# A change to a kernel

A Trainium2 kernel in Tile. Each change is traced through the code before it is run; then its result is given, and at the end why.

## The inputs

From the reference program:

~~~python
D_MODEL = 1024
BATCH = 1
SEQ = 256
DEPTH = 2
GRID_W = 64
CTX_LEN = 256
GLA_HEADS = 4
GLA_DK = 32
GLA_DV = 64
GLA_GATE_RANK = 16
GLA_TAU = 16.0
GLA_CHUNK = 64
HY_CH = 256
HY_ORDER = 2
HY_EMB = 33
HY_FILTER_HIDDEN = 64
HY_DECAY_TARGET = 1e-2
HY_FAST_DECAY = 0.3
HY_SLOW_DECAY = 1.5
SHORT_CONV = 3
MLA_HEADS = 8
MLA_Q_RANK = 256
MLA_KV_RANK = 128
MLA_NOPE = 64
MLA_ROPE = 32
MLA_V = 64
MLA_SCALE = (MLA_NOPE + MLA_ROPE) ** -0.5
ROPE_BASE = 10000.0
Q_BLOCK = 128
D_FF = 2816
N_EXPERTS = 8
TOP_K = 2
EXPERT_FF = 3584
D_MIX = GLA_HEADS * GLA_DV + HY_CH + MLA_HEADS * MLA_V
IN_SPLITS = (GLA_HEADS * GLA_DK, GLA_HEADS * GLA_DK, GLA_HEADS * GLA_DV, GLA_HEADS * GLA_DV,
             2 * GLA_GATE_RANK, 3 * HY_CH, MLA_Q_RANK, MLA_KV_RANK, MLA_ROPE)
IN_COLS = sum(IN_SPLITS)
F32 = jnp.float32
kernel_name = "hybrid_gla_hyena_mla_dit_block"
~~~

The reference program's inputs, by name, type and shape:

~~~text
x: float32 [1, 256, 1024]
c: float32 [1, 1024]
ctx: float32 [1, 256, 1024]
c_ctx: float32 [1024]
w_mod: float32 [2, 1024, 6144]
b_mod: float32 [2, 6144]
w_in: float32 [2, 1024, 1984]
gla_w_gate: float32 [2, 2, 16, 128]
gla_b_gate: float32 [2, 2, 128]
gla_norm_g: float32 [2, 64]
hy_conv_w: float32 [2, 3, 768]
hy_conv_b: float32 [2, 768]
hy_f_w1: float32 [2, 33, 64]
hy_f_b1: float32 [2, 64]
hy_f_freq1: float32 [2, 64]
hy_f_w2: float32 [2, 64, 64]
hy_f_b2: float32 [2, 64]
hy_f_freq2: float32 [2, 64]
hy_f_w3: float32 [2, 64, 1024]
hy_f_b3: float32 [2, 1024]
hy_skip: float32 [2, 2, 256]
hy_norm_g: float32 [2, 256]
mla_q_norm_g: float32 [2, 256]
mla_w_uq: float32 [2, 256, 768]
mla_kv_norm_g: float32 [2, 128]
mla_w_ukv: float32 [2, 128, 1024]
mla_norm_g: float32 [2, 512]
w_out: float32 [2, 1024, 1024]
ln_g: float32 [2, 2, 1024]
ln_b: float32 [2, 2, 1024]
ffn_w1: float32 [1, 1024, 2816]
ffn_w3: float32 [1, 1024, 2816]
ffn_w2: float32 [1, 2816, 1024]
moe_router: float32 [1, 1024, 8]
moe_w1: float32 [1, 8, 1024, 3584]
moe_w3: float32 [1, 8, 1024, 3584]
moe_w2: float32 [1, 8, 3584, 1024]
~~~

## The kernel

This version passes the check below. Parts that the changes do not touch are left out, as marked.

~~~python
import math
from contextlib import ExitStack
import numpy as np
import concourse.bass as bass
import concourse.tile as tile
from concourse import mybir
from concourse._compat import with_exitstack
F32 = mybir.dt.float32
F32R = mybir.dt.float32r
I32 = mybir.dt.int32
AF = mybir.ActivationFunctionType
ALU = mybir.AluOpType
AX = mybir.AxisListType
PSUM = bass.MemoryType.PSUM
P = 128
NGP = 40
NGB = 22
NMR = 3
NMP = 2
D = 1024
KC = 8
L = 256
C = 64
NL = 2
D_FF = 2816
NF = D_FF // P
NE = 8
E_FF = 3584
ALPHA = (2.0 * NL) ** 0.25
MLA_SCALE = 96 ** -0.5
INV2PI = float(np.float32(1.0 / (2.0 * math.pi)))
MAGIC = 12582912.0
# ... lines 33 to 35 left out
PI_LO = 3.1415925
R_CONV_W, R_CONV_B, R_SKIP, R_HYG, R_QNG, R_KVG, R_MLAG, R_GLAG, R_FF1, R_FB1, R_FF2, R_FB2, R_LNG, R_LNB, R_C, R_CC = (
    0, 18, 24, 28, 30, 32, 33, 37, 38, 39, 40, 41, 42, 58, 74, 82)
def shape_tables():
# ... lines 40 to 54 left out
    same = (i[:, None] // C) == (i[None, :] // C)
# ... lines 56 to 69 left out
    inv = 10000.0 ** (-np.arange(0, half, 2) / half)
# ... lines 71 to 77 left out
    t["k_rope"] = np.stack([np.tile(cs, (4, 1)), np.tile(sn, (4, 1))])
# ... lines 79 to 83 left out
    t["k_perm"] = np.tile(pm, (4, 1))
    tt = np.arange(L, dtype=np.float32) / np.float32(L - 1)
# ... lines 86 to 91 left out
    t["k_iota"] = np.tile(np.arange(256)[None, :], (P, 1)) * 1.0
# ... lines 93 to 113 left out
    hy = np.zeros((NL, 65, 1152), np.float32)
# ... lines 115 to 119 left out
    wg = np.zeros((NL, 33, 256), np.float32)
# ... lines 121 to 136 left out
def tile_backbone(ctx: ExitStack, tc: tile.TileContext, A: dict, out: bass.AP, dbg=None, upto=99):
    nc = tc.nc
    V, S, G, PE = nc.vector, nc.scalar, nc.gpsimd, nc.tensor
    cp = ctx.enter_context(tc.tile_pool(name="cp", bufs=1))
    rp = ctx.enter_context(tc.tile_pool(name="rp", bufs=4))
    sp = ctx.enter_context(tc.tile_pool(name="sp", bufs=4))
    wp = ctx.enter_context(tc.tile_pool(name="wp", bufs=4))
    es = ctx.enter_context(ExitStack())
    gp = es.enter_context(tc.tile_pool(name="gp", bufs=NGP, side="right"))
    es2 = ctx.enter_context(ExitStack())
    gb = es2.enter_context(tc.tile_pool(name="gb", bufs=NGB))
    pp = ctx.enter_context(tc.tile_pool(name="pp", bufs=4, space=PSUM))
    gcur = [gb]
    cnt = [0]
    def nm(s):
        cnt[0] += 1
        return f"{s}_{cnt[0]}"
    def bank(s, tag, shape=None, dt=F32):
        return pp.tile(shape or [P, 512], dt, name=nm(s), tag="p" + tag)
    def t2(s, shape=None, dt=F32):
        return gp.tile(shape or [P, 512], dt, name=nm(s), tag="t2")
    def tb2(s, shape=None, dt=F32):
        return gcur[0].tile(shape or [P, 512], dt, name=nm(s), tag="t2")
    def const(shape, s, dt=F32):
        return cp.tile(shape, dt, name=s, tag=s)
    def small(shape, s, dt=F32, bufs=4):
        return sp.tile(shape, dt, name=nm(s), tag=s, bufs=bufs)
    def act(o, i, f, bias=0.0, scale=1.0, **kw):
        S.activation(o, i, f, bias=bias, scale=scale, **kw)
    def cpy(o, i, eng="v"):
        if eng == "s":
            S.activation(o, i, AF.Copy)
        elif eng == "g":
            G.tensor_copy(o, i)
        else:
            V.tensor_copy(o, i)
    def tt(o, a, b, op, eng=None):
        (eng or V).tensor_tensor(out=o, in0=a, in1=b, op=op)
    def ts(o, a, s1, op0, s2=None, op1=None, eng=None):
        if op1 is None:
            (eng or V).tensor_scalar(o, a, s1, None, op0=op0)
        else:
            (eng or V).tensor_scalar(o, a, s1, s2, op0=op0, op1=op1)
    def stt(o, a, s, b, op0, op1):
        V.scalar_tensor_tensor(o, a, s, b, op0=op0, op1=op1)
    def mm(o, l, r, start=True, stop=True, **kw):
        PE.matmul(o, l, r, start=start, stop=stop, **kw)
    def dump(name, ap):
        if dbg is not None and name in dbg:
            nc.sync.dma_start(dbg[name], ap)
    def split(hi, lo, src, eng="s"):
        cpy(hi, src, eng)
        tt(lo, src, hi.bitcast(F32), ALU.subtract)
    def mm3(o, l, r, start, stop, **kw):
        lh, ll = l
        rh, rl = r
        mm(o, lh, rh, start, False, **kw)
        mm(o, lh, rl, False, False, **kw)
        mm(o, ll, rh, False, stop, **kw)
    def ap(t, off, dims):
        return bass.AP(tensor=t.tensor, offset=t.offset + off, ap=dims)
    def weave(main, *others):
        for _ in main:
            for g, n in others:
                for _ in range(n):
                    next(g, None)
    def drain(*gens):
        for g in gens:
            for _ in g:
                pass
    stk = []
    for l in range(NL):
        s = t2("stk", [P, P])
        nc.sync.dma_start(s, A["p_stk"][l])
        stk.append(s)
    cst = const([P, 936], "cst")
    nc.sync.dma_start(cst, A["k_cst"][:, 0:936])
    ident = cst[:, 0:128]
    cum = cst[:, 128:392].rearrange("p (d f) -> p d f", d=2)
    cmask = cst[:, 392:648].rearrange("p (d f) -> p d f", d=2)
# ... lines 217 to 219 left out
    for l in range(NL):
        ps = bank("colps", "a")
        PE.transpose(ps[:, :P], stk[l], ident)
        ct = const([P, P], f"colT{l}")
        cpy(ct, ps[:, :P])
        colT.append(ct)
    def col(l, r, n=1):
        return colT[l][:, r:r + n]
    ones = const([P, P], "ones")
    V.memset(ones, 1.0)
    eps6 = const([P, 1], "eps6")
    V.memset(eps6, 1e-6)
    lnsc = const([P, 1], "lnsc")
    V.memset(lnsc, math.log(MLA_SCALE))
    nhalf = const([P, 8], "nhalf")
    V.memset(nhalf, -0.5)
    def load_fwd(eng):
        r = [tb2("fwd") for _ in range(2)]
        for b in range(2):
            eng.dma_start(r[b], A["k_fwd"][P * b:P * b + P])
        return r
    def load_inv():
        r = [tb2("inv", [P, 2, 256]) for _ in range(2)]
        for b in range(2):
            nc.sync.dma_start(r[b], A["k_inv"][b])
        return r
    scol = const([P, KC, 32], "scol")
    V.memset(scol, 0.0)
    e = small([P, 16], "csil")
    act(e, col(0, R_C, 16), AF.Exp, scale=-1.0)
    ts(e, e, 1.0, ALU.add)
    V.reciprocal(e, e)
    for s in range(2):
        tt(scol[:, :, s], col(0, R_C + 8 * s, 8), e[:, 8 * s:8 * s + 8], ALU.mult)
    def wload(dst, src):
        nc.sync.dma_start(dst, src)
    def rawt(s, shape):
        return rp.tile(shape, F32, name=nm(s), tag="raw")
# ... lines 258 to 275 left out
        ps = bank("modT", "b", [P, 4, 4, 32])
# ... lines 277 to 280 left out
    def gemvs(*a):
        for l, r in a:
            yield from gemv(l, r)
    def mvec(l, j, s):
        return modT[l][j // 2][:, :, 2 * (j % 2):2 * (j % 2) + 2, s].rearrange("p q g -> p g q")
    def gate_rows(l, j, s, dst):
        for h in range(2):
            nc.sync.dma_start(dst[h], ap(grd[l, (j - 2) // 3, s, h], 0, [[0, P], [1, 512]]))
    spill = tc.dram_tile([NL, 2, P, 1280], F32, name="spill")
    frs = [const([P, 4], f"frs{l}") for l in range(NL)]
    def filter_loads(l):
        f12 = t2("f12")
        nc.sync.dma_start(f12[0:65, 0:128], A["p_hy"][l, :, 0:128])
        f3 = [t2("f3") for _ in range(2)]
        for o in range(2):
            nc.sync.dma_start(f3[o][0:65], A["p_hy"][l, :, 128 + 512 * o:640 + 512 * o])
        return f12[0:33, 0:64], f12[0:64, 64:128], f3
    def filters(l, fz, fw):
        fwd, zT, dec = fz
        f1, f2, f3 = fw
        def sine(ps, ff, fb, dst):
            w = t2("sine")
            a, k = w[0:64, 0:256], w[0:64, 256:512]
            ts(a, ps[0:64, 0:256], fb[0:64], ALU.add, ff[0:64], ALU.mult)
            ts(k, a, INV2PI, ALU.mult, MAGIC, ALU.add)
            ts(k, k, MAGIC, ALU.subtract)
            for c in (C1, C2, C3):
                stt(a, k, -c, a, ALU.mult, ALU.add)
            ts(a, a, PI_LO, ALU.min, -PI_LO, ALU.max)
            act(dst, a, AF.Sin)
        ps = bank("fl1", "a")
# ... lines 312 to 315 left out
        ps = bank("fl2", "a")
# ... lines 317 to 321 left out
        sqs = {}
# ... lines 323 to 341 left out
        for o in range(2):
# ... lines 343 to 371 left out
            yield
    def load_spec(l, o):
        fa, fb, fc = tb2("sfa", [P, 2, 256]), tb2("sfb", [P, 2, 256]), tb2("sfc")
        nc.sync.dma_start(fa.rearrange("p r c -> p (r c)"), spill[l, o, :, 0:512])
        nc.sync.dma_start(fb.rearrange("p r c -> p (r c)"), spill[l, o, :, 512:1024])
        nc.sync.dma_start(fc[:, 0:256], spill[l, o, :, 1024:1280])
        return fa, fb, fc[:, 0:256]
    def filter_consts(eng):
        fwd = load_fwd(eng)
        zT = t2("zT")[0:33, 0:256]
        eng.dma_start(zT, A["k_z"])
        dec = t2("dec", [P, 2, 256])
        eng.dma_start(dec, A["k_dec"])
        return fwd, zT, dec
    def w2split(shape):
        return (wp.tile(shape, F32R, name=nm("whi"), tag="whi"), wp.tile(shape, F32R, name=nm("wlo"), tag="wlo"))
    def wsplit(raw):
        hi, lo = w2split([P] + list(raw.shape[1:]))
        split(hi, lo, raw)
        return hi, lo
    def t4(s):
        return [t2(s), t2(s)]
    class HT:
        def __init__(self, n):
            self.hi = [None] * n
            self.lo = [None] * n
            self.raw = [None] * n
    def to_hT(h, s, xs, gcol, bcol, alloc, rawonly=False):
        sl = slice(L * s, L * s + L)
        for c2 in range(KC // 2):
            ps = bank("xT", "b", [P, 2, 256])
            raw = t2("hraw", [P, 2, 256])
            for i in range(2):
# ... lines 405 to 417 left out
                cpy(h.hi[c][:, sl], raw[:, i], "s")
                tt(h.lo[c][:, sl], raw[:, i], h.hi[c][:, sl].bitcast(F32), ALU.subtract)
        return h
    def modcols(l, js, jh, ns, lng=None, lnb=None):
        g = small([P, 2, KC], "mg")
        b = small([P, 2, KC], "mb")
        for s in range(ns):
            g4 = g[:, s].rearrange("p (g q) -> p g q", q=4)
            b4 = b[:, s].rearrange("p (g q) -> p g q", q=4)
            ts(g4, mvec(l, js, s), 1.0, ALU.add)
            if lng is None:
                cpy(b4, mvec(l, jh, s))
            else:
                tt(b[:, s], g[:, s], lnb, ALU.mult)
                tt(b4, b4, mvec(l, jh, s), ALU.add)
                tt(g[:, s], g[:, s], lng, ALU.mult)
        return g, b
    def wgroup(l, c0, n):
        raw = rawt("wi", [P, KC, n])
        wload(raw, A["w_in"][l, :, c0:c0 + n].rearrange("(c p) f -> p c f", p=P))
        return raw
    def feat(w, m, h, n0, n):
        ps = bank("pf", "b")
        for k in range(KC):
            mm3(ps[:m, :n], (w[0][:, k, :m], w[1][:, k, :m]),
                (h.hi[k][:, n0:n0 + n], h.lo[k][:, n0:n0 + n]), k == 0, k == KC - 1)
        return ps
    def tokm(raw, h, nb):
        pss = [bank("pt", "b", [P, 2, 256]) for _ in range(nb // 2)]
        for kh in range(2):
            w = wsplit(raw[:, 4 * kh:4 * kh + 4, :])
            for k in range(4):
                c = 4 * kh + k
                for b in range(nb):
                    mm3(pss[b // 2][:, b % 2], (h.hi[c][:, P * b:P * b + P], h.lo[c][:, P * b:P * b + P]),
                        (w[0][:, k], w[1][:, k]), c == 0 and b % 2 == 0, c == KC - 1, skip_group_check=True)
        return pss
    def rms_bcast(srcs, n, nfeat, lnscale=None):
        ps = bank("rms", "b")
        for i, sq in enumerate(srcs):
            mm(ps[:, :n], ones, sq[:, :n], i == 0, i == len(srcs) - 1)
        r = t2("rmsr")
        act(r[:, :n], ps[:, :n], AF.Ln, bias=eps6, scale=1.0 / nfeat)
        act(r[:, :n], r[:, :n], AF.Exp, scale=-0.5, bias=0.0 if lnscale is None else lnscale)
        return r
    class M:
        pass
    def mixer_parts(l, h):
        m = M()
        NQ = 4 if l == 0 else 2
        NT = P * NQ
        NS = NQ // 2
        m.yT = yT = HT(KC)
        half = {}
        def th(name, alloc, dt=F32):
            if NT == 512:
                return alloc(name, dt=dt)
            if name in half:
                return half.pop(name)[:, 256:512]
            half[name] = alloc(name, dt=dt)
            return half[name][:, 0:256]
        def put_y(c, raw):
            yT.hi[c] = th("yhi", t2, F32R)
            yT.lo[c] = th("ylo", t2, F32R)
            split(yT.hi[c], yT.lo[c], raw)
        def load_rope():
            rope = []
            for i in range(2):
                r = t2("rope")
                nc.sync.dma_start(r, A["k_rope"][i])
                rope.append(r)
            return rope
        def inproj():
            m.wg = t2("wg")[0:33, 0:256]
            nc.sync.dma_start(m.wg, A["p_wg"][l])
            raw = rawt("wi", [P, KC, 64])
            wload(raw, A["p_ak"][l].rearrange("(c p) f -> p c f", p=P))
            ps = feat(wsplit(raw), 64, h, 0, 512)
            m.alrT = t2("alrT")
            cpy(m.alrT[0:32], ps[0:32], "s")
            V.memset(m.alrT[32:33], 1.0)
            m.krT = t2("krT")
            cpy(m.krT[32:64], ps[32:64])
            yield
            raw = wgroup(l, 0, 256)
            qps = feat(wsplit(raw[:, :, 0:128]), P, h, 0, NT)
            m.qa = t2("qa")
            act(m.qa[:, :NT], qps[:, :NT], AF.Copy, scale=32 ** -0.5)
            kps = feat(wsplit(raw[:, :, 128:256]), P, h, 0, 512)
            m.ka = t2("ka")
            cpy(m.ka, kps, "s")
            yield
            m.va = [t2("va", [P, 2, 256]) for _ in range(2)]
            for i, ps in enumerate(tokm(wgroup(l, 256, 256), h, 4)):
                cpy(m.va[i], ps, "s")
            yield
            m.sga = [t2("sga", [P, 2, 256]) for _ in range(NQ // 2)]
            for i, ps in enumerate(tokm(wgroup(l, 512, 256), h, NQ)):
                act(m.sga[i], ps, AF.Silu)
            yield
            raw = wgroup(l, 1824, 128)
            ps = feat(wsplit(raw), P, h, 0, 512)
            m.ckvn = t2("ckv")
            cpy(m.ckvn, ps)
            sq = t2("sq")
            act(sq, ps, AF.Square)
            yield
            r = rms_bcast([sq], 512, 128)
            stt(m.ckvn, m.ckvn, col(l, R_KVG), r, ALU.mult, ALU.mult)
            raw = wgroup(l, 1568, 256)
            m.cq, sqs = [], []
            for j in range(2):
                ps = feat(wsplit(raw[:, :, P * j:P * j + P]), P, h, 0, NT)
                a = th("cq", t2)
                cpy(a, ps[:, :NT])
                b = th("sq", t2)
                act(b, ps[:, :NT], AF.Square)
                m.cq.append(a)
                sqs.append(b)
                yield
            r = rms_bcast(sqs, NT, 256, lnsc)
            for j in range(2):
                stt(m.cq[j], m.cq[j], col(l, R_QNG + j), r[:, :NT], ALU.mult, ALU.mult)
            m.uc = []
            for g in range(3):
                raw = wgroup(l, 800 + 256 * g, 256)
                for j in range(2):
                    ci = 2 * g + j
                    ps = feat(wsplit(raw[:, :, P * j:P * j + P]), P, h, 0, NT)
                    u = th("uc", tb2)
                    act(u, ps[:, :NT], AF.Identity, bias=col(l, R_CONV_B + ci), scale=col(l, R_CONV_W + 6 + ci))
                    u3 = u.rearrange("p (s t) -> p s t", t=L)
                    p3 = ps[:, :NT].rearrange("p (s t) -> p s t", t=L)
                    stt(u3[:, :, 1:L], p3[:, :, 0:L - 1], col(l, R_CONV_W + ci), u3[:, :, 1:L], ALU.mult, ALU.add)
                    stt(u3[:, :, 0:L - 1], p3[:, :, 1:L], col(l, R_CONV_W + 12 + ci), u3[:, :, 0:L - 1], ALU.mult, ALU.add)
                    m.uc.append(u)
                    yield
            dump(f"uc{l}", m.uc[0])
        def gla():
            la = []
            for i in range(2):
                zp = bank("zg", "a", [P, 2, 256])
                a = [t2("la", [P, 2, 256]), t2("lau", [P, 2, 256])]
                for j in range(2):
                    b = 2 * i + j
                    mm(zp[:, j], m.alrT[0:33, P * b:P * b + P], m.wg)
                u = a[1]
                act(u, zp, AF.Abs)
                act(u, u, AF.Exp, scale=-1.0)
                act(u, u, AF.Ln, bias=ones[:, 0:1])
                stt(a[0], zp, 0.0, u, ALU.min, ALU.subtract)
                la.append(a[0])
            yield
            order = ((4, 5, 6, 7, 0, 1, 2, 3), (7, 6, 5, 4, 3, 2, 1, 0))
            ops = [bank("oa", "b", [P, 2, 256]) for _ in range(NQ // 2)]
            fresh = [True] * (NQ // 2)
            def omm(b, rows, cols, lhsT, rhs, **kw):
                o = ops[b // 2][rows, b % 2, cols]
                mm(o, lhsT, rhs, fresh[b // 2], False, skip_group_check=True, **kw)
                fresh[b // 2] = False
            for d in range(2):
                bps = bank("bm", "a")
                xps = bank("gext", "a", [P, 4, 4])
                for b in range(4):
                    lad = la[b // 2][:, b % 2, P * d:P * d + P]
                    mm(bps[:, P * b:P * b + P], lad, cum[:, d, 0:P])
                    mm(xps[:, b], lad, cum[:, d, P:P + 4])
                qt, kt = t2("qt"), t2("kt")
                ex = small([P, 4, 4], "gex")
                act(kt, bps, AF.Exp, scale=-1.0)
                act(qt[:, :NT], bps[:, :NT], AF.Exp)
                act(ex, xps, AF.Exp)
                tt(kt, kt, m.ka, ALU.mult)
                tt(qt[:, :NT], qt[:, :NT], m.qa[:, :NT], ALU.mult)
# ... lines 592 to 619 left out
                for i, c in enumerate(od):
# ... lines 621 to 639 left out
                    e_ = ee[:, i:i + 1]
                    if prev is None:
                        ts(st, a_, e_, ALU.mult)
                    else:
                        tt(st, a_, prev, ALU.add)
                        ts(st, st, e_, ALU.mult)
                    prev = st
                    if od[i + 1] // 2 < NQ:
                        sbd = small([P, 256], "gsbd")
                        tt(sbd.rearrange("p (h e) -> p h e", e=64), st[:, None, :].to_broadcast([P, 4, 64]),
                           bd.rearrange("p (h e) -> p h e", e=64), ALU.mult, G)
                    if i % 2 == 1:
                        yield
                yield
            m.ya = []
            for i in range(NQ // 2):
                sq = t2("osq", [P, 2, 256])
                act(sq, ops[i], AF.Square)
                ss = small([P, 8], "gss")
                V.tensor_reduce(ss, sq.rearrange("p b (h e) -> p (b h) e", e=64), axis=AX.X, op=ALU.add)
                act(ss, ss, AF.Ln, bias=eps6, scale=1.0 / 64)
                act(ss, ss, AF.Exp, scale=-0.5)
                y = t2("ya", [P, 2, 256])
                tt(y, ops[i], m.sga[i], ALU.mult)
                y8 = y.rearrange("p b (h e) -> p (b h) e", e=64)
                tt(y8, y8, ss[:, :, None].to_broadcast([P, 8, 64]), ALU.mult)
                m.ya.append(y)
            dump(f"ya{l}", m.ya[0][:, 0])
            yield
            for c in range(2):
                ps = bank("yaT", "a")
                for b in range(NQ):
                    PE.transpose(ps[:, P * b:P * b + P], m.ya[b // 2][:, b % 2, P * c:P * c + P], ident)
                raw = t2("yar")
                act(raw[:, :NT], ps[:, :NT], AF.Copy, scale=col(l, R_GLAG))
                put_y(c, raw[:, :NT])
            yield
        def hyena():
            uc = m.uc
            fwd, inv = load_fwd(nc.sync), load_inv()
            cur = [uc[0], uc[1]]
            spec = load_spec(l, 0)
            for o in range(2):
                fa, fb, fc = spec
                ut = []
                for tb in range(2):
                    ps = bank("uT", "b")
                    for s in range(NS):
                        for cb in range(2):
                            PE.transpose(ps[:, 256 * s + P * cb:256 * s + P * cb + P],
                                         cur[cb][:, L * s + P * tb:L * s + P * tb + P], ident)
                    u = th("ut", tb2)
                    cpy(u, ps[:, :NT], "s")
                    ut.append(u)
                yield
                Y = [None] * 4
                for fbk in range(2):
                    ups = []
                    for base in (0, 256):
                        ps = bank("U", "b")
                        for tb in range(2):
                            mm(ps[:, :NT], fwd[tb][:, base + P * fbk:base + P * fbk + P], ut[tb], tb == 0, tb == 1)
                        ups.append(ps[:, :NT].rearrange("p (s c) -> p s c", c=256))
                    a_ = fa[:, fbk:fbk + 1].to_broadcast([P, NS, 256])
# ... lines 704 to 717 left out
                for cb in range(2):
# ... lines 719 to 722 left out
                    z = th("z", tb2)
                    ts(z, cur[cb], col(l, R_SKIP + 2 * o + cb), ALU.mult)
                    stt(z, ps[:, :NT], frs[l][:, 2 * o + cb:2 * o + cb + 1], z, ALU.mult, ALU.add)
                    tt(z, z, uc[2 + 2 * o + cb], ALU.mult, G)
                    new.append(z)
                    yield
                cur = new
            dump(f"hy{l}", cur[0])
            sqs = []
            for cb in range(2):
                b = th("hsq", tb2)
                act(b, cur[cb], AF.Square)
                sqs.append(b)
            r = rms_bcast(sqs, NT, 256)
            yield
            for cb in range(2):
                stt(cur[cb], cur[cb], col(l, R_HYG + cb), r[:, :NT], ALU.mult, ALU.mult)
                put_y(2 + cb, cur[cb])
            yield
        def mla():
            wm = [t2("wmla") for _ in range(5)]
            for i in range(5):
                nc.sync.dma_start(wm[i], A["p_mla"][l, :, 512 * i:512 * i + 512])
            wn = [wm[k].rearrange("p (h e) -> p h e", e=64) for k in range(2)]
            wr = wm[2].rearrange("p (k h e) -> p k h e", k=2, e=32)
            wk, wv = [w.rearrange("p (h e) -> p h e", e=64) for w in wm[3:5]]
            wt = t2("wt", [P, 2, 8, 2, 2, 8])
            wr6 = wr.rearrange("p k h (a b e) -> p k h a b e", a=2, b=2)
            for k in range(2):
                ts(wt[:, k, :, :, 0], wr6[:, k, :, :, 1], -1.0, ALU.mult, eng=G)
                G.tensor_copy(wt[:, k, :, :, 1], wr6[:, k, :, :, 0])
            rope = load_rope()
            kps = bank("krot", "a")
            mm(kps[32:64], perm[32:64, :], m.krT[32:64], tile_position=(32, 32))
            krr = t2("krr")
            tt(krr[32:64], kps[32:64], rope[1][32:64], ALU.mult)
            tt(m.krT[32:64], m.krT[32:64], rope[0][32:64], ALU.mult)
            tt(m.krT[32:64], m.krT[32:64], krr[32:64], ALU.add)
            yield
            vm = []
            for b in range(4):
                ps = bank("vm", "a")
                mm(ps, m.ckvn[:, P * b:P * b + P], wv.rearrange("p h e -> p (h e)"))
                v_ = t2("vm")
                cpy(v_, ps, "s")
                vm.append(v_)
            yield
            qr = []
            for j in range(2):
                p1, p2 = bank("qr", "a"), bank("qrr", "a")
                for k in range(2):
                    mm(p1[:, :NT], wr[:, k, 4 * j:4 * j + 4].rearrange("p h e -> p (h e)"), m.cq[k], k == 0, k == 1)
                for k in range(2):
                    mm(p2[:, :NT], wt[:, k, 4 * j:4 * j + 4].rearrange("p h a b e -> p (h a b e)"), m.cq[k], k == 0, k == 1)
                a, b = th("qr", t2), th("qrr", t2)
                tt(a, p1[:, :NT], rope[0][:, :NT], ALU.mult)
                tt(b, p2[:, :NT], rope[1][:, :NT], ALU.mult)
                tt(a, a, b, ALU.add, G)
                qr.append(a)
                yield
            yc = [t2("yc", [P, 8, 64]) for _ in range(NQ)]
            for hg in range(2):
                kT, qT = [], []
                for j in (2 * hg, 2 * hg + 1):
# ... lines 787 to 789 left out
                    for k in range(2):
                        mm(p2[:, :NT], wn[k][:, 2 * j:2 * j + 2].rearrange("p h e -> p (h e)"), m.cq[k], k == 0, k == 1)
                    for i in range(2):
                        hh = 2 * j + i
                        k_ = t2("kT")
                        cpy(k_[0:64], ps[64 * i:64 * i + 64], "s" if i else "v")
                        G.tensor_copy(k_[64:96], m.krT[32:64])
                        kT.append(k_)
                        q_ = th("qT", t2)
                        cpy(q_[0:64], p2[64 * i:64 * i + 64, :NT], "v" if i else "s")
                        G.tensor_copy(q_[64:96], qr[hh // 4][32 * (hh % 4):32 * (hh % 4) + 32])
                        qT.append(q_)
                    yield
                units = [(b, i) for b in range(NQ) for i in range(4)]
                st = {}
                sums = {}
                ops = {}
                def kv(b):
                    return (0, 4) if b < 2 else (2, 2)
                for u in range(len(units) + 2):
                    if u < len(units):
                        b, i = units[u]
                        k0, nk = kv(b)
                        n = P * nk
                        if i == 0:
                            sums[b] = small([P, 4], "msum")
                            ops[b] = None
                        ps = bank("sm", "a")
                        mm(ps[:, :n], qT[i][0:96, P * b:P * b + P], kT[i][0:96, P * k0:P * k0 + n])
                        m1 = small([P, 1], "mmax", bufs=8)
                        V.tensor_reduce(m1, ps[:, :n], axis=AX.X, op=ALU.max, negate=True)
                        pr = t2("pr")
                        act(pr[:, :n], ps[:, :n], AF.Exp, bias=m1, accum_out=sums[b][:, i:i + 1])
                        st[u] = pr
                    if 1 <= u <= len(units):
# ... lines 825 to 829 left out
                        for q in range(nk):
                            PE.transpose(pt[:, P * q:P * q + P], pr[:, P * q:P * q + P], ident)
                        pT = t2("pT")
                        cpy(pT[:, :n], pt[:, :n], "s" if u % 2 else "v")
                        st[u - 1] = pT
                    if u >= 2:
                        b, i = units[u - 2]
                        k0, nk = kv(b)
                        if i == 0:
                            ops[b] = bank("om", "a", [P, 8, 64])
                        hh = 4 * hg + i
                        for q in range(nk):
                            mm(ops[b][:, i], st[u - 2][:, P * q:P * q + P], vm[k0 + q][:, 64 * hh:64 * hh + 64],
                               q == 0, q == nk - 1)
                        del st[u - 2]
                        if i == 3:
                            V.reciprocal(sums[b], sums[b])
                            tt(yc[b][:, 4 * hg:4 * hg + 4], ops[b][:, 0:4], sums[b][:, :, None].to_broadcast([P, 4, 64]), ALU.mult)
                    yield
            for b in range(NQ):
                ss = small([P, 1], "mss")
                sq = t2("sq")
                yf = yc[b].rearrange("p h e -> p (h e)")
                act(sq, yf, AF.Square, accum_out=ss)
                act(ss, ss, AF.Ln, bias=eps6, scale=1.0 / 512)
                act(ss, ss, AF.Exp, scale=-0.5)
                ts(yf, yf, ss, ALU.mult)
            dump(f"yc{l}", yc[0].rearrange("p h e -> p (h e)"))
            yield
            for c in range(4):
                ps = bank("ycT", "a")
                for b in range(NQ):
                    PE.transpose(ps[:, P * b:P * b + P], yc[b].rearrange("p h e -> p (h e)")[:, P * c:P * c + P], ident)
                raw = t2("ycr")
                act(raw[:, :NT], ps[:, :NT], AF.Copy, scale=col(l, R_MLAG + c))
                put_y(4 + c, raw[:, :NT])
            yield
        m.inproj, m.gla, m.hyena, m.mla = inproj, gla, hyena, mla
        return m
    def rows(src):
        r = t4("lnrow")
        for hf in range(2):
            nc.sync.dma_start(r[hf], ap(src, 512 * hf, [[0, P], [1, 512]]))
        return r
    def layernorm(r):
        st = small([P, 2, 6], "bst")
        for i in range(2):
            V.bn_stats(st[:, i], r[i])
        mv = small([P, 2], "bmv")
        V.bn_aggr(mv, st)
        rstd = small([P, 2], "rstd")
        ts(rstd[:, 0:1], mv[:, 1:2], 1e-5, ALU.add)
        tt(rstd[:, 0:1], rstd[:, 0:1], nhalf[:, 0:1], ALU.pow, G)
        ts(rstd[:, 1:2], mv[:, 0:1], rstd[:, 0:1], ALU.mult, -1.0, ALU.mult)
        act(r[0], r[0], AF.Identity, bias=rstd[:, 1:2], scale=rstd[:, 0:1])
        ts(r[1], r[1], mv[:, 0:1], ALU.subtract, rstd[:, 0:1], ALU.mult)
    def affine(r, gain, bias, a, eng=None):
        for i in range(2):
            tt(a[i], r[i], gain[i], ALU.mult, eng)
            tt(a[i], a[i], bias[i], ALU.add, eng)
        return a
    def proj_out(l, yT, nb, fin):
        def w(hf, kh):
            raw = rawt("wo", [P, 4, 512])
            wload(raw, A["w_out"][l, 512 * kh:512 * kh + 512, 512 * hf:512 * hf + 512].rearrange("(c p) f -> p c f", p=P))
            return raw
        def mul(acc, b, k, hl, j):
            mm3(acc, (yT.hi[k][:, P * b:P * b + P], yT.lo[k][:, P * b:P * b + P]), (hl[0][:, j], hl[1][:, j]),
                k == 0, k == KC - 1)
# ... lines 899 to 919 left out
    def gates_of(l, j, ns):
        gt = [t4("gate") for _ in range(ns)]
        for s in range(ns):
            gate_rows(l, j, s, gt[s])
        return gt
    class Post:
        def __init__(self, gt, xs, then, scaled=False):
            self.gt, self.xs, self.then, self.scaled = gt, xs, then, scaled
            self.r = {}
        def __call__(self, b, hf, ps):
            r = self.r.setdefault(b, self.xs[b])
            t = t2("part")
            tt(t, ps, self.gt[b // 2][hf], ALU.mult)
            if self.scaled:
                tt(r[hf], r[hf], t, ALU.add)
            else:
                stt(r[hf], r[hf], ALPHA, t, ALU.mult, ALU.add)
            if hf == 1:
                layernorm(r)
                if b % 2:
                    self.then(b // 2, [self.r[b - 1], r])
    def load_x(nb, src):
        xs = []
        for b in range(nb):
            x = t4("x0")
            for hf in range(2):
                nc.sync.dma_start(x[hf], src(b)[:, 512 * hf:512 * hf + 512])
            xs.append(x)
        return xs
    def x_in(b):
        return (A["x"][0] if b < 2 else A["ctx"][0])[P * (b % 2):P * (b % 2) + P]
# ... lines 951 to 963 left out
    ip, gl = m.inproj(), m.gla()
    for _ in range(4):
        next(ip)
    weave(ip, (gl, 1))
    g1 = gemvs((0, 1), (0, 2))
# ... lines 969 to 976 left out
    h = HT(KC)
    fin = Post(gt, xs, lambda s, r: to_hT(h, s, r, g, b_, tb2))
    drain(proj_out(0, m.yT, 4, fin))
    gt = gates_of(0, 5, 2)
    lg, lb = rows(A["ln_g"][0, 0]), rows(A["ln_b"][0, 0])
    xs = [affine(fin.r[b], lg, lb, fin.r[b], G) for b in range(4)]
    dump("xs0", xs[0][0])
    if upto <= 4:
        return
    def ffn_up(t):
        raws = []
        for key in ("ffn_w1", "ffn_w3"):
            raw = rawt(key, [P, KC, 256])
            wload(raw, A[key][0, :, 256 * t:256 * t + 256].rearrange("(c p) f -> p c f", p=P))
            raws.append(raw)
        for j in range(2):
            p1 = feat(wsplit(raws[0][:, :, P * j:P * j + P]), P, h, 0, 512)
            p3 = feat(wsplit(raws[1][:, :, P * j:P * j + P]), P, h, 0, 512)
            s = t2("fsil")
            act(s, p1, AF.Silu)
            tt(s, p3, s, ALU.mult)
            hi, lo = t2("fhi", dt=F32R), t2("flo", dt=F32R)
            split(hi, lo, s)
            yield (hi, lo)
    def w2tiles(f0, n, hf):
        r = []
        for c0 in range(0, n, 4):
            k = min(4, n - c0)
            raw = rawt("w2", [P, k, 512])
            wload(raw, A["ffn_w2"][0, P * (f0 + c0):P * (f0 + c0 + k), 512 * hf:512 * hf + 512]
                  .rearrange("(c p) f -> p c f", p=P))
            r += [wsplit(raw[:, q:q + 2]) for q in range(0, k, 2)]
        return r
    def dmul(acc, hid, b, f, n, w):
        mm3(acc, (hid[f][0][:, P * b:P * b + P], hid[f][1][:, P * b:P * b + P]), (w[f // 2][0][:, f % 2], w[f // 2][1][:, f % 2]),
            f == 0, f == n - 1)
    def ffn_down(f0, hid, first, last, fin):
        n = len(hid)
        if last:
            ws = [w2tiles(f0, n, hf) for hf in range(2)]
            for b in range(4):
                for hf in range(2):
                    acc = bank("w2", "a")
                    for f in range(n):
                        dmul(acc, hid, b, f, n, ws[hf])
                    fin(b, hf, acc)
            return
        for hf in range(2):
            acc = [bank("w2", "a") for _ in range(4)]
            w = w2tiles(f0, n, hf)
            for f in range(n):
                for b in range(4):
                    dmul(acc[b], hid, b, f, n, w)
            for b in range(4):
                t = t2("part")
                tt(t, acc[b], gt[b // 2][hf], ALU.mult)
                if first:
                    stt(xs[b][hf], xs[b][hf], ALPHA, t, ALU.mult, ALU.add)
                else:
                    tt(xs[b][hf], xs[b][hf], t, ALU.add, G)
    def later():
        yield from gemv(1, 0)
        yield from filters(1, filter_consts(nc.sync), filter_loads(1))
    g1_ = {}
    def next_h(s, r):
        if s == 0:
            g1_["g"], g1_["b"] = modcols(1, 1, 0, 2, col(0, R_LNG + 8, 8), col(0, R_LNB + 8, 8))
            g1_["h"] = HT(KC)
        to_hT(g1_["h"], s, r, g1_["g"], g1_["b"], t2)
# ... lines 1046 to 1048 left out
    pend = None
    for gi in range(len(cuts) - 1):
        hid = []
        for t in range(cuts[gi], cuts[gi + 1]):
            for x in ffn_up(t):
                hid.append(x)
                next(lt, None)
                next(lt, None)
                if pend is not None:
                    ffn_down(*pend)
                    pend = None
        pend = (2 * cuts[gi], hid, gi == 0, gi == len(cuts) - 2, fin)
    drain(lt)
    ffn_down(*pend)
    h, xh = g1_["h"], fin.r
    dump("xh1", xh[0][0])
    es2.close()
    gcur[0] = gp
    kp_ = ctx.enter_context(tc.tile_pool(name="kp", bufs=1))
    mr = ctx.enter_context(tc.tile_pool(name="mr", bufs=NMR))
    lg, lb = rows(A["ln_g"][0, 1]), rows(A["ln_b"][0, 1])
    xsp = tc.dram_tile([2, P, D], F32, name="xsp")
    for b in range(2):
        affine(xh[b], lg, lb, xh[b], G)
        for hf in range(2):
            nc.sync.dma_start(xsp[b, :, 512 * hf:512 * hf + 512], xh[b][hf])
    dump("xs1", xh[0][0])
    if upto <= 5:
        return
    m = mixer_parts(1, h)
    ip, gl = m.inproj(), m.gla()
    for _ in range(4):
        next(ip)
    weave(ip, (gl, 1))
    g1 = gemvs((1, 1), (1, 2))
    weave(m.hyena(), (gl, 1), (ml := m.mla(), 3), (g1, 2))
    drain(gl, ml, g1)
    gt = gates_of(1, 2, 1)
    xs = load_x(2, lambda b: xsp[b])
    g, b_ = modcols(1, 4, 3, 1, col(1, R_LNG, 8), col(1, R_LNB, 8))
    h = HT(KC)
    fin = Post(gt, xs, lambda s, r: to_hT(h, s, r, g, b_, t2, True))
    drain(proj_out(1, m.yT, 2, fin))
    xh = fin.r
# ... lines 1093 to 1101 left out
    def keep(shape, s, dt=F32):
        return kp_.tile(shape, dt, name=s, tag=s)
# ... lines 1104 to 1114 left out
        V.tensor_reduce(m_, lg8, axis=AX.X, op=ALU.max)
# ... lines 1116 to 1120 left out
        V.tensor_reduce(im, q, axis=AX.X, op=ALU.min)
# ... lines 1122 to 1173 left out
    mp = ctx.enter_context(tc.tile_pool(name="mp", bufs=2, side="right"))
    macc = mp.tile([P, 2, D], F32, name="macc", tag="macc", bufs=1)
    ri = [0]
    def eraw(s, src):
        i = ri[0] % (NMR + 4 + NMP)
        ri[0] += 1
        if i < NMR:
            raw = mr.tile([P, 2048], F32, name=nm(s), tag="raw")
        elif i < NMR + 4:
            raw = rawt(s, [P, 2048])
        else:
            raw = mp.tile([P, 2048], F32, name=nm(s), tag="mraw", bufs=NMP)
        return raw
    def up(st, key, t):
        ps = bank("eh", "b")
        e = st["e"]
        for kh in range(2):
            raw = eraw(key, None).rearrange("p (c f) -> p c f", f=512)
            wload(raw, A[key][0, e, 512 * kh:512 * kh + 512, 512 * t:512 * t + 512].rearrange("(c p) f -> p c f", p=P))
            for kq in range(2):
                w = wsplit(raw[:, 2 * kq:2 * kq + 2])
                for k in range(2):
                    c = 4 * kh + 2 * kq + k
                    mm3(ps, (st["xeh"][:, c], st["xel"][:, c]), (w[0][:, k], w[1][:, k]), c == 0, c == KC - 1)
        return ps
# ... lines 1199 to 1213 left out
    def gather(e, s0):
        st = {"e": e}
        ohr = mp.tile([P, 2, P], F32R, name=nm("ohr"), tag="ohr")
        ohg = mp.tile([P, 2, P], F32, name=nm("ohg"), tag="ohg")
        ohT = mp.tile([P, 2, P], F32, name=nm("ohT"), tag="ohT")
# ... lines 1219 to 1221 left out
        xe = mp.tile([P, KC, P], F32, name=nm("xe"), tag="xe", bufs=1)
        xeh = mp.tile([P, KC, P], F32R, name=nm("xeh"), tag="xeh")
        xel = mp.tile([P, KC, P], F32R, name=nm("xel"), tag="xel")
# ... lines 1225 to 1242 left out
    def mid(st, t, p1, p3):
        s = mp.tile([P, 512], F32, name=nm("esil"), tag="esil")
        act(s, p1, AF.Silu)
        tt(s, p3, s, ALU.mult)
        ps = bank("eT", "a")
# ... lines 1248 to 1252 left out
        hi = mp.tile([P, 4, P], F32R, name=nm("ehi"), tag="ehi", bufs=3)
        lo = mp.tile([P, 4, P], F32R, name=nm("elo"), tag="elo", bufs=3)
        split(hi, lo, ps.rearrange("p (a b) -> p a b", b=P))
        st["h"][t] = (hi, lo)
    def scatter(st, first, gated):
        ye = mp.tile([P, D], F32, name=nm("ye"), tag="ye", bufs=1)
# ... lines 1259 to 1271 left out
    def experts(s0, fresh):
        nxt = gather(0, s0)
        pend = None
        for e in range(NE):
            st = nxt
            for t in range(7):
# ... lines 1278 to 1287 left out
                if t == 3 and e == NE - 1 and fresh:
                    for b in range(2):
                        for hf in range(2):
                            sl = slice(512 * hf, 512 * hf + 512)
                            xk = mp.tile([P, 512], F32, name=nm("xk"), tag="xk")
# ... lines 1293 to 1297 left out
    grow = mp.tile([P, D], F32, name="grow", tag="grow", bufs=1)
# ... lines 1299 to 1303 left out
    lrow = [mp.tile([P, D], F32, name=nm("lrow"), tag=t) for t in ("xeh", "xel")]
# ... lines 1305 to 1314 left out
_INS = ["x", "c", "ctx", "c_ctx", "w_mod", "b_mod", "w_in", "gla_w_gate", "gla_b_gate", "gla_norm_g", "hy_conv_w",
# ... lines 1316 to 1318 left out
_DEV = ["x", "ctx", "w_mod", "w_in", "w_out", "ln_g", "ln_b", "ffn_w1", "ffn_w3", "ffn_w2", "moe_router", "moe_w1",
        "moe_w3", "moe_w2"]
def device_inputs(inputs):
    a = {k: np.ascontiguousarray(np.asarray(inputs[k])) for k in _INS}
    return {**{k: a[k] for k in _DEV}, **pack(a), **shape_tables()}
def kernel(**inputs):
# ... lines 1325 to 1328 left out
    for k, a in device_inputs(inputs).items():
        arrays[f"in_{k}_dram"] = a
        A[k] = nc.dram_tensor(f"in_{k}_dram", a.shape, mybir.dt.from_np(a.dtype), kind="ExternalInput").ap()
    out = nc.dram_tensor("out_0_dram", (1, L, D), F32, kind="ExternalOutput").ap()
# ... lines 1333 to 1337 left out
~~~

## The check

Each version is built for the chip and then run in the instruction-level simulator with its race detector on. The run must end, and the outputs must be finite and agree with the reference within bounds. A version can fail by a data race, a semaphore race, a deadlock, NaN or inf, wrong values, a read of memory that it has not written, or a refusal by the build. The simulator fills memory that was never written with NaN and refuses most reads of bytes that still belong to an earlier tile. Tile gives a tile its slot at its first write; tiles of one tag take their slots in the order in which the code first writes them, while other ready work may be reordered; a deadlock over slots is found when the kernel is built.

## Change 1, to the kernel above

~~~diff
--- before.py
+++ after.py
@@ -229,8 +229,6 @@
     V.memset(ones, 1.0)
     eps6 = const([P, 1], "eps6")
     V.memset(eps6, 1e-6)
-    lnsc = const([P, 1], "lnsc")
-    V.memset(lnsc, math.log(MLA_SCALE))
     nhalf = const([P, 8], "nhalf")
     V.memset(nhalf, -0.5)
     def load_fwd(eng):
@@ -436,10 +434,11 @@
         raw = rawt("wi", [P, KC, n])
         wload(raw, A["w_in"][l, :, c0:c0 + n].rearrange("(c p) f -> p c f", p=P))
         return raw
-    def feat(w, m, h, n0, n):
-        ps = bank("pf", "b")
+    def feat(w, m, h, n0, n, ps=None):
+        if ps is None:
+            ps = bank("pf", "b")
         for k in range(KC):
-            mm3(ps[:m, :n], (w[0][:, k, :m], w[1][:, k, :m]),
+            mm3(ps[:m, n0:n0 + n], (w[0][:, k, :m], w[1][:, k, :m]),
                 (h.hi[k][:, n0:n0 + n], h.lo[k][:, n0:n0 + n]), k == 0, k == KC - 1)
         return ps
     def tokm(raw, h, nb):
@@ -452,14 +451,21 @@
                     mm3(pss[b // 2][:, b % 2], (h.hi[c][:, P * b:P * b + P], h.lo[c][:, P * b:P * b + P]),
                         (w[0][:, k], w[1][:, k]), c == 0 and b % 2 == 0, c == KC - 1, skip_group_check=True)
         return pss
-    def rms_bcast(srcs, n, nfeat, lnscale=None):
+    def rsqrt(o, i, n, scale, eps):
+        ts(o, i, scale, ALU.mult, eps, ALU.add)
+        tt(o, o, nhalf[:, 0:1].to_broadcast([P, n]), ALU.pow, G)
+    def rms_bcast(srcs, n, nfeat, gain=1.0):
+        nb = n // P
         ps = bank("rms", "b")
-        for i, sq in enumerate(srcs):
-            mm(ps[:, :n], ones, sq[:, :n], i == 0, i == len(srcs) - 1)
-        r = t2("rmsr")
-        act(r[:, :n], ps[:, :n], AF.Ln, bias=eps6, scale=1.0 / nfeat)
-        act(r[:, :n], r[:, :n], AF.Exp, scale=-0.5, bias=0.0 if lnscale is None else lnscale)
-        return r
+        for b in range(nb):
+            for i, sq in enumerate(srcs):
+                mm(ps[:, b:b + 1], sq[:, P * b:P * b + P], ones[:, 0:1], i == 0, i == len(srcs) - 1)
+        r = small([P, 4], "rmsr")
+        rsqrt(r[:, :nb], ps[:, :nb], nb, 1.0 / (nfeat * gain * gain), 1e-6 / (gain * gain))
+        ps = bank("rmsb", "b")
+        for b in range(nb):
+            mm(ps[:, P * b:P * b + P], r[:, b:b + 1].to_broadcast([P, P]), ident)
+        return ps
     class M:
         pass
     def mixer_parts(l, h):
@@ -488,8 +494,13 @@
                 rope.append(r)
             return rope
         def inproj():
+            parts = ((p_low, p_qk, p_v, p_gate, p_ckv, p_cq, p_hyena), (p_gate, p_cq, p_low, p_qk, p_v, p_ckv, p_hyena))[l]
             m.wg = t2("wg")[0:33, 0:256]
             nc.sync.dma_start(m.wg, A["p_wg"][l])
+            for p in parts:
+                yield from p()
+            dump(f"uc{l}", m.uc[0])
+        def p_low():
             raw = rawt("wi", [P, KC, 64])
             wload(raw, A["p_ak"][l].rearrange("(c p) f -> p c f", p=P))
             ps = feat(wsplit(raw), 64, h, 0, 512)
@@ -499,6 +510,7 @@
             m.krT = t2("krT")
             cpy(m.krT[32:64], ps[32:64])
             yield
+        def p_qk():
             raw = wgroup(l, 0, 256)
             qps = feat(wsplit(raw[:, :, 0:128]), P, h, 0, NT)
             m.qa = t2("qa")
@@ -507,14 +519,17 @@
             m.ka = t2("ka")
             cpy(m.ka, kps, "s")
             yield
+        def p_v():
             m.va = [t2("va", [P, 2, 256]) for _ in range(2)]
             for i, ps in enumerate(tokm(wgroup(l, 256, 256), h, 4)):
                 cpy(m.va[i], ps, "s")
             yield
+        def p_gate():
             m.sga = [t2("sga", [P, 2, 256]) for _ in range(NQ // 2)]
             for i, ps in enumerate(tokm(wgroup(l, 512, 256), h, NQ)):
                 act(m.sga[i], ps, AF.Silu)
             yield
+        def p_ckv():
             raw = wgroup(l, 1824, 128)
             ps = feat(wsplit(raw), P, h, 0, 512)
             m.ckvn = t2("ckv")
@@ -524,6 +539,7 @@
             yield
             r = rms_bcast([sq], 512, 128)
             stt(m.ckvn, m.ckvn, col(l, R_KVG), r, ALU.mult, ALU.mult)
+        def p_cq():
             raw = wgroup(l, 1568, 256)
             m.cq, sqs = [], []
             for j in range(2):
@@ -535,9 +551,10 @@
                 m.cq.append(a)
                 sqs.append(b)
                 yield
-            r = rms_bcast(sqs, NT, 256, lnsc)
+            r = rms_bcast(sqs, NT, 256, MLA_SCALE)
             for j in range(2):
                 stt(m.cq[j], m.cq[j], col(l, R_QNG + j), r[:, :NT], ALU.mult, ALU.mult)
+        def p_hyena():
             m.uc = []
             for g in range(3):
                 raw = wgroup(l, 800 + 256 * g, 256)
@@ -552,21 +569,22 @@
                     stt(u3[:, :, 0:L - 1], p3[:, :, 1:L], col(l, R_CONV_W + 12 + ci), u3[:, :, 0:L - 1], ALU.mult, ALU.add)
                     m.uc.append(u)
                     yield
-            dump(f"uc{l}", m.uc[0])
         def gla():
-            la = []
+            la, zps, us = [], [], []
             for i in range(2):
-                zp = bank("zg", "a", [P, 2, 256])
-                a = [t2("la", [P, 2, 256]), t2("lau", [P, 2, 256])]
+                zps.append(bank("zg", "a", [P, 2, 256]))
                 for j in range(2):
                     b = 2 * i + j
-                    mm(zp[:, j], m.alrT[0:33, P * b:P * b + P], m.wg)
-                u = a[1]
-                act(u, zp, AF.Abs)
+                    mm(zps[i][:, j], m.alrT[0:33, P * b:P * b + P], m.wg)
+                us.append(t2("lau", [P, 2, 256]))
+                act(us[i], zps[i], AF.Abs)
+            for u in us:
                 act(u, u, AF.Exp, scale=-1.0)
+            for u in us:
                 act(u, u, AF.Ln, bias=ones[:, 0:1])
-                stt(a[0], zp, 0.0, u, ALU.min, ALU.subtract)
-                la.append(a[0])
+            for u, zp in zip(us, zps):
+                la.append(t2("la", [P, 2, 256]))
+                stt(la[-1], zp, 0.0, u, ALU.min, ALU.subtract)
             yield
             order = ((4, 5, 6, 7, 0, 1, 2, 3), (7, 6, 5, 4, 3, 2, 1, 0))
             ops = [bank("oa", "b", [P, 2, 256]) for _ in range(NQ // 2)]
@@ -657,8 +675,7 @@
                 act(sq, ops[i], AF.Square)
                 ss = small([P, 8], "gss")
                 V.tensor_reduce(ss, sq.rearrange("p b (h e) -> p (b h) e", e=64), axis=AX.X, op=ALU.add)
-                act(ss, ss, AF.Ln, bias=eps6, scale=1.0 / 64)
-                act(ss, ss, AF.Exp, scale=-0.5)
+                rsqrt(ss, ss, 8, 1.0 / 64, 1e-6)
                 y = t2("ya", [P, 2, 256])
                 tt(y, ops[i], m.sga[i], ALU.mult)
                 y8 = y.rearrange("p b (h e) -> p (b h) e", e=64)
@@ -675,10 +692,11 @@
                 put_y(c, raw[:, :NT])
             yield
         def hyena():
+            fwd, inv = load_fwd(nc.sync), load_inv()
+            spec = load_spec(l, 0)
+            yield
             uc = m.uc
-            fwd, inv = load_fwd(nc.sync), load_inv()
             cur = [uc[0], uc[1]]
-            spec = load_spec(l, 0)
             for o in range(2):
                 fa, fb, fc = spec
                 ut = []
@@ -752,6 +770,7 @@
                 ts(wt[:, k, :, :, 0], wr6[:, k, :, :, 1], -1.0, ALU.mult, eng=G)
                 G.tensor_copy(wt[:, k, :, :, 1], wr6[:, k, :, :, 0])
             rope = load_rope()
+            yield
             kps = bank("krot", "a")
             mm(kps[32:64], perm[32:64, :], m.krT[32:64], tile_position=(32, 32))
             krr = t2("krr")
@@ -793,11 +812,11 @@
                         hh = 2 * j + i
                         k_ = t2("kT")
                         cpy(k_[0:64], ps[64 * i:64 * i + 64], "s" if i else "v")
-                        G.tensor_copy(k_[64:96], m.krT[32:64])
+                        cpy(k_[64:96], m.krT[32:64], "v" if i else "s")
                         kT.append(k_)
                         q_ = th("qT", t2)
                         cpy(q_[0:64], p2[64 * i:64 * i + 64, :NT], "v" if i else "s")
-                        G.tensor_copy(q_[64:96], qr[hh // 4][32 * (hh % 4):32 * (hh % 4) + 32])
+                        cpy(q_[64:96], qr[hh // 4][32 * (hh % 4):32 * (hh % 4) + 32], "s" if i else "v")
                         qT.append(q_)
                     yield
                 units = [(b, i) for b in range(NQ) for i in range(4)]
@@ -846,20 +865,22 @@
                             V.reciprocal(sums[b], sums[b])
                             tt(yc[b][:, 4 * hg:4 * hg + 4], ops[b][:, 0:4], sums[b][:, :, None].to_broadcast([P, 4, 64]), ALU.mult)
                     yield
+            ss = small([P, 4], "mss")
+            yf = [y.rearrange("p h e -> p (h e)") for y in yc]
             for b in range(NQ):
-                ss = small([P, 1], "mss")
-                sq = t2("sq")
-                yf = yc[b].rearrange("p h e -> p (h e)")
-                act(sq, yf, AF.Square, accum_out=ss)
-                act(ss, ss, AF.Ln, bias=eps6, scale=1.0 / 512)
-                act(ss, ss, AF.Exp, scale=-0.5)
-                ts(yf, yf, ss, ALU.mult)
+                act(t2("sq"), yf[b], AF.Square, accum_out=ss[:, b:b + 1])
+            rsqrt(ss[:, :NQ], ss[:, :NQ], NQ, 1.0 / 512, 1e-6)
+            for b in range(NQ):
+                if b % 2:
+                    act(yf[b], yf[b], AF.Copy, scale=ss[:, b:b + 1])
+                else:
+                    ts(yf[b], yf[b], ss[:, b:b + 1], ALU.mult)
             dump(f"yc{l}", yc[0].rearrange("p h e -> p (h e)"))
             yield
             for c in range(4):
                 ps = bank("ycT", "a")
                 for b in range(NQ):
-                    PE.transpose(ps[:, P * b:P * b + P], yc[b].rearrange("p h e -> p (h e)")[:, P * c:P * c + P], ident)
+                    PE.transpose(ps[:, P * b:P * b + P], yf[b][:, P * c:P * c + P], ident)
                 raw = t2("ycr")
                 act(raw[:, :NT], ps[:, :NT], AF.Copy, scale=col(l, R_MLAG + c))
                 put_y(4 + c, raw[:, :NT])
@@ -990,8 +1011,13 @@
             wload(raw, A[key][0, :, 256 * t:256 * t + 256].rearrange("(c p) f -> p c f", p=P))
             raws.append(raw)
         for j in range(2):
-            p1 = feat(wsplit(raws[0][:, :, P * j:P * j + P]), P, h, 0, 512)
-            p3 = feat(wsplit(raws[1][:, :, P * j:P * j + P]), P, h, 0, 512)
+            ws = [wsplit(raws[i][:, :, P * j:P * j + P]) for i in range(2)]
+            if t == 0 and j == 0:
+                p1, p3 = feat(ws[0], P, h, 0, 256), feat(ws[1], P, h, 0, 256)
+                feat(ws[0], P, h, 256, 256, p1)
+                feat(ws[1], P, h, 256, 256, p3)
+            else:
+                p1, p3 = feat(ws[0], P, h, 0, 512), feat(ws[1], P, h, 0, 512)
             s = t2("fsil")
             act(s, p1, AF.Silu)
             tt(s, p3, s, ALU.mult)
@@ -1076,12 +1102,16 @@
     if upto <= 5:
         return
     m = mixer_parts(1, h)
-    ip, gl = m.inproj(), m.gla()
-    for _ in range(4):
+    ip, gl, hy, ml = m.inproj(), m.gla(), m.hyena(), m.mla()
+    for _ in range(3):
         next(ip)
+    next(ml)
+    for _ in range(3):
+        next(ip)
+    next(hy)
     weave(ip, (gl, 1))
     g1 = gemvs((1, 1), (1, 2))
-    weave(m.hyena(), (gl, 1), (ml := m.mla(), 3), (g1, 2))
+    weave(hy, (gl, 1), (ml, 3), (g1, 2))
     drain(gl, ml, g1)
     gt = gates_of(1, 2, 1)
     xs = load_x(2, lambda b: xsp[b])
~~~

### Trace

1. Hunks in order:
 - `lnsc` is removed.
 - `feat` takes an optional `ps` and writes columns `n0:n0 + n`.
 - `rsqrt` is new. `rms_bcast` is rebuilt with two "pb" banks and a small `[P,4]` tile, and returns PSUM.
 - `inproj` is cut into parts, with a new order for l=1.
 - `gla`'s prologue is regrouped, with tiles `lau`,`lau`,`la`,`la` and two "pa" banks. Its norm uses `rsqrt`.
 - `hyena` loads fwd, inv and spec, then yields, before reading `m.uc`.
 - `mla` yields after its loads. The kT/qT copies move from G to V/S. The closing norm is batched into one `[P,4]` tile.
 - `ffn_up` splits the first pair of products into column halves.
 - The layer 1 driver advances `ml` and `hy` inside `inproj`. `NGP = 40` is not touched.

2. `feat`. Every printed caller except the new one passes n0=0, so `ps[:m, 0:n]` is as before. In the new use, p1 columns 0:256 finish their group (k=7, stop), p3 does the same, then p1 columns 256:512 open with start=True. Does that start harm columns 0:255? The Trainium skill's PSUM page says that `first_mm` clears the bits of the bank and not its data. The first group is already complete, so its sums stay. `act(s, p1, ...)` comes after both halves.

3. `rms_bcast`, n=512. For b=0..3, `mm(ps[:, b:b+1], sq[:, P*b:P*b+P], ones[:, 0:1])` gives [128 tokens,1], summed over the feature partitions. With two srcs (cq), i=0 starts and i=1 stops before b advances, so no open group is cleared. `rsqrt` reads PSUM on V, writes SBUF, and then `pow` on G sees only SBUF (`r`, `nhalf`). The second product has lhsT[k,m]=r[k] and rhs=ident, so out[m,n]=r[n]: the wanted row broadcast. For the gain, (s/(n g²)+eps/g²)^-0.5 = g(s/n+eps)^-0.5, which equals the old Exp bias of log(MLA_SCALE). For l=1, n=256 gives nb=2, and the written columns 0:256 match `r[:, :NT]`.

4. Is the PSUM result a legal operand? `stt(m.ckvn, m.ckvn, col(...), r, ...)` has one PSUM tensor input on V and the other in SBUF. The hyena and cq uses are the same in form. In `gla`, `rsqrt(ss, ss, 8, ...)` needs in1 of [P,8], which `nhalf[:, 0:1].to_broadcast([P, 8])` supplies, and `ss` is SBUF.

5. mla tail. `ss[:, b:b+1]` is written for b<NQ, and `rsqrt` touches `:NQ` only, so for NQ=2 columns 2 and 3 are never read. The copies of `m.krT[32:64]` to partitions 64:96 on V/S have a single input.

6. Order of definitions in layer 1. Parts are gate, cq, low, qk, v, ckv, hyena. Yields are gate 1, cq 2, low 1, qk 1, v 1, ckv 1, hyena 6. Three nexts finish gate and both cq products. `next(ml)` issues the wmla, wt and rope work, which reads nothing of `m`. Three more nexts run the cq norm with low, then qk, then v. `next(hy)` loads only. `weave(ip, (gl, 1))` then runs ckv before the first gla step. gla reads alrT, wg, qa, ka and va, all made by then. `uc = m.uc` comes after the yield, when hyena resumes with inproj exhausted. Names are sound.

7. Do the early loads fit in tag "t2" of `gp`, with 40 slots? After `es2.close()`, `gcur[0] = gp`, so `tb2` also draws from these 40. Live tiles just after `next(hy)`:
 - h: `to_hT(g1_["h"], ..., t2)`, 8 hi and 8 lo, each read as 512 columns: 16. They are needed until the sixth p_hyena product.
 - wg 1, sga 1 (NQ//2=1), cq 1 (two halves through `th`): 19. The cq `sq` is finished.
 - mla: `wm` 5, `wt` 1, `rope` 2: 27. All are read after mla's new yield.
 - alrT 1, krT 1: 29. qa 1, ka 1: 31. va 2: 33.
 - hyena: fwd 2, inv 2, spec (`sfa`, `sfb`, `sfc`) 3: 40.
 The pool is exactly full. The allocation of h is partly left out, but `feat` reads `h.hi[k]` and `h.lo[k]` over 512 columns for eight k, so 16 full slots are needed.

8. Next trip: p_ckv writes `ckvn` and `sq`, two more. Can reordering free slots? The gla products `mm(zps[i][:, j], m.alrT..., m.wg)` need only "pa" banks, so they may run ahead and retire alrT and wg. That leaves 38, and `ckvn` and `sq` bring it to 40. Next in code order is `lau` 0. The ckv `sq` can retire through the ready rms product, so `lau` 0 fits at 40.

9. Then comes `lau` 1, the 41st. What could retire?
 - h: needs all six p_hyena products. Each takes a "pb" bank of 4, and a bank is released only after `u` is written. `u` is a t2 tile first written after `lau` 1. The sixth product therefore cannot get its bank.
 - qa, ka, va, sga: their readers come after `qt`, `kt` or `ya`, or feed banks behind them.
 - krT, rope: the readers write `krr` and later tiles.
 - wm, wt, cq: their last products need "pa" banks whose evacuations write later t2 tiles.
 - fwd, inv: need `ut`. spec: needs the U products.
 - ckvn: read by the vm products, the last of them behind further banks, and `vm` is t2.
 - `lau` 0: read by `stt` into `la`, first written after `lau` 1.
 Nothing retires, so the slot wait closes on itself.

10. Cross-check at the end of inproj, ignoring gla temporaries. h 16, krT, qa, ka, va 2, sga, ckvn, cq make 24. mla adds 8 and hyena 7, giving 39. la 2 makes 41 and uc 3 makes 44. In the old order the same point holds 29 plus gla temporaries, because mla and hyena loaded only after h was dead. The overshoot is thus several slots, not a rounding matter.

11. Layer 0's driver is partly left out. The printed part does not advance mla or hyena inside inproj, and `tb2` there has its own 22 slots. No fault can be shown there.

12. Weighing. The arithmetic, operand legality and PSUM groups all close. The one fault found is the slot cycle in layer 1, which holds on every schedule that keeps first-write order within the tag. The forecast is that the build finds a deadlock over the `gp` t2 slots around the first gla tiles of layer 1, before any value is computed.

Verdict before the run: it deadlocks (chance of passing: 8 in 100).

### Result

The version deadlocked.

~~~text
DeadlockException: Deadlock detected!
Tile moe_w2_1688_7986 (needed by I-7987, InstDMACopy from kernel.py::253) is waiting for a slot of tag 'raw' of pool 'mr' (bufs=3); all of that tag's slots are held by moe_w1_1634_7771, moe_w1_1639_7793, moe_w3_1645_7816.
Tile lau_1250_6171 (needed by I-6172, InstActivation from kernel.py::165) is waiting for a slot of tag 't2' of pool 'gp' (bufs=40); all of that tag's slots are held by ckv_1245_6159, cq_1194_5835, fwd_1234_6114, fwd_1235_6115, hhi_1134_5520, hhi_1136_5527, hhi_1140_5536, hhi_1142_5543, hhi_1146_5552, hhi_1148_5559, hhi_1152_5568, hhi_1154_5575, hlo_1135_5521, hlo_1137_5528, hlo_1141_5537, hlo_1143_5544, hlo_1147_5553, hlo_1149_5560, hlo_1153_5569, hlo_1155_5576, inv_1236_6118, inv_1237_6119, ka_1224_6000, krT_1215_5936, lau_1248_6166, qa_1220_5969, rope_1205_5885, rope_1206_5887, sfa_1238_6122 [cut]
Tile wm_1391_6786 (needed by I-6787, InstDMACopy from kernel.py::253) is waiting for a slot of tag 'raw' of pool 'rp' (bufs=4); all of that tag's slots are held by wm_1335_6587, wm_1336_6593, wm_1367_6685, wm_1368_6691.
If the tiles on a line above must be live at the same time, raise bufs= for their tag or give some of them another tag.
  line 1363, in kernel: with tile.TileContext(nc, schedule_with_timeline_sim=True) as tc:
~~~

## Trying a fix

Steps 7 to 9 already found this: `lau_1250` is their 41st tile, against `t2` of `gp` with bufs=40, held by `lau_1248`, `ckv_1245`, `rope`, `fwd`, `inv` and `h` tiles (list cut). `next(ml)` and `next(hy)` must come once `h` can retire; lines `mr` and `rp` likely wait downstream.

~~~diff
--- before.py
+++ after.py
@@ -1104,11 +1104,14 @@
     m = mixer_parts(1, h)
     ip, gl, hy, ml = m.inproj(), m.gla(), m.hyena(), m.mla()
-    for _ in range(3):
+    for _ in range(6):
         next(ip)
+    for _ in range(6):
+        next(ip)
+        next(gl)
     next(ml)
-    for _ in range(3):
-        next(ip)
     next(hy)
     weave(ip, (gl, 1))
+    for _ in range(2):
+        next(gl)
     g1 = gemvs((1, 1), (1, 2))
     weave(hy, (gl, 1), (ml, 3), (g1, 2))
~~~

The loads now follow the fifth `uc`. The sixth writes the other half of that tile, so the 16 tiles of `h` retire without a new slot. Then 13 lasting tiles plus 15 loads make 28, leaving 12 for `gla`. Two extra steps bring `gla` to nine steps before hyena computes. The left-out `gla` temporaries, and the values of the new norms, remain the risk; passing is likely. Chance of passing: 77 in 100.

The patched version passed the check.

The build and the values pass, though nothing was run on a chip. The patch cures the fault: the sixth `uc` product needs no new slot when the loads ask for theirs. It gives up the loads' lead over `p_ckv` and five `uc` products, and for `mla` the lead over `p_low`, `p_qk` and `p_v` too. The waits in `mr` and `rp` went with it, though the patch touches neither pool. "must come once `h` can retire" is too strong, since slots outside `t2` of `gp` would also do if SBUF had room for them. No run tested the two added `next(gl)` alone.

## Why change 1 failed

Tiles of one tag take their slots in the order of their first writes, so a tile that waits can be served only by a holder whose remaining accesses need, directly or through a wait on another tag, neither that tile nor a later one of its tag. The rule is in the stated check. Before the change `mla` and `hyena` first ran in the weave after `inproj` had ended, when the readers of `h` could all finish, and that order protected the 40 slots.

On a chip. The build stops while the instructions are being ordered, so no program exists and nothing reaches a chip.

The trace in hindsight. Steps 7 to 9 decided it, and they hold; `alrT` is absent from the names that the message prints, which fits step 8. Step 10's recount also holds: 24, 39, 41, 44, against 29 in the old order. Step 7 rested the 16 slots of `h` on partly left-out code; the message lists eight `hhi` and eight `hlo`, which settles it. Step 11's doubt about layer 0 is settled for the check only by the patched version, which passed with the same layer 0 driver. Steps 2 to 5 on arithmetic and operands fit that pass as well.

To carry over. When a change moves first writes of a tag earlier, count the live tiles of that tag from the new point on, including those reached through an alias such as `gcur`, and where the count passes `bufs` ask whether some holder can retire without the waiting tile or one that is first written later.
